# A change to a kernel

A Trainium2 kernel in raw Bass. Each change is traced through the code before it is run; then its result is given, and at the end why.

## The inputs

From the reference program:

~~~python
D_MODEL = 1024
BATCH = 1
SEQ = 512
DEPTH = 2
GRID_W = 64
CTX_LEN = 256
N_MIXERS = 2
N_CONV_LAYERS = (DEPTH + 1) // 2
N_NA_LAYERS = DEPTH // 2
CONV_WIDTH = 31
NA_HEADS = 16
NA_HEAD_DIM = D_MODEL // NA_HEADS
NA_KH = 8
NA_KW = 16
NA_KB_W = 2 * NA_KW
NA_NCB = GRID_W // NA_KW
D_FF = ((8 * D_MODEL // 3 + 127) // 128) * 128
FFN_CONV_WIDTH = 3
N_MOD = 6
RMS_EPS = 1e-6
LN_EPS = 1e-5
NEG_INF = -1e30
kernel_name = 'hybrid_conv_natten_dit_block'
_drawn_inputs = setup_inputs
def setup_inputs(seed: int = 0) -> dict:
    key = jax.random.key(seed)
    ks = iter(jax.random.split(key, 32))
    D, F = D_MODEL, D_FF
    def nrm(shape, s):
        return jax.random.normal(next(ks), shape, jnp.float32) * s
    def gain(shape):
        return 1.0 + nrm(shape, 0.05)
    return {
        'x': nrm((BATCH, SEQ, D), 1.0),
        'c': nrm((BATCH, D), 1.0),
        'ctx': nrm((BATCH, CTX_LEN, D), 1.0),
        'c_ctx': nrm((D,), 1.0),
        'mod_w': nrm((DEPTH, D, N_MOD * D), 0.5 * D ** -0.5),
        'mod_b': nrm((DEPTH, N_MOD * D), 0.02),
        'mix_pre_g': gain((DEPTH, D)),
        'mix_post_g': gain((DEPTH, D)),
        'ffn_pre_g': gain((DEPTH, D)),
        'ffn_post_g': gain((DEPTH, D)),
        'cv_w_pw1': nrm((N_CONV_LAYERS, D, 2 * D), D ** -0.5),
        'cv_b_pw1': nrm((N_CONV_LAYERS, 2 * D), 0.02),
        'cv_w_dw': nrm((N_CONV_LAYERS, CONV_WIDTH, D), CONV_WIDTH ** -0.5),
        'cv_b_dw': nrm((N_CONV_LAYERS, D), 0.02),
        'cv_ln_g': gain((N_CONV_LAYERS, D)),
        'cv_ln_b': nrm((N_CONV_LAYERS, D), 0.02),
        'cv_w_pw2': nrm((N_CONV_LAYERS, D, D), D ** -0.5),
        'cv_b_pw2': nrm((N_CONV_LAYERS, D), 0.02),
        'na_w_qkv': nrm((N_NA_LAYERS, D, 3 * D), D ** -0.5),
        'na_w_o': nrm((N_NA_LAYERS, D, D), D ** -0.5),
        'na_rpb': nrm((N_NA_LAYERS, NA_HEADS, 2 * NA_KH - 1, 2 * NA_KW - 1), 0.5),
        'ffn_w_up': nrm((DEPTH, D, 2 * F), D ** -0.5),
        'ffn_w_dw': nrm((DEPTH, FFN_CONV_WIDTH, F), FFN_CONV_WIDTH ** -0.5),
        'ffn_b_dw': nrm((DEPTH, F), 0.02),
        'ffn_w_down': nrm((DEPTH, F, D), F ** -0.5),
    }
def setup_inputs(seed=0):
    import zlib
    import numpy as np
    out = dict(_drawn_inputs(seed))
    spreads = {}
    factors = {'mix_pre_g': 2.71,
     'mix_post_g': 2.726,
     'ffn_post_g': 2.815,
     'cv_b_pw1': 8.0,
     'cv_b_dw': 3.941,
     'cv_ln_g': 2.868,
     'cv_ln_b': 7.479,
     'cv_b_pw2': 4.441,
     'ffn_b_dw': 7.896}
    for name, (base, spread) in spreads.items():
        noise = np.random.default_rng([zlib.crc32(name.encode()), seed]).standard_normal(out[name].shape)
        drawn = base * np.exp(spread * noise) if base else spread * noise
        out[name] = jnp.asarray(drawn.astype(out[name].dtype))
    for name, factor in factors.items():
        out[name] = (out[name] * factor).astype(out[name].dtype)
    return out
~~~

## The kernel

This version passes the check below. Parts that the changes do not touch are left out, as marked.

~~~python
from contextlib import ExitStack
import concourse.bass as bass
from concourse import mybir
F32 = mybir.dt.float32
F32R = mybir.dt.float32r
ALU = mybir.AluOpType
# ... lines 7 to 12 stand in the diff
LN_EPS = 1e-5
GRID_W, NA_KH, NA_KW = 64, 8, 16
KB_W = 2 * NA_KW
LAT, CTX = "lat", "ctx"
def col_starts():
    return [min(max(n * NA_KW - NA_KW // 2, 0), GRID_W - KB_W) for n in range(GRID_W // NA_KW)]
class Phase:
    def __init__(self, name, kind, side, iters, kts, src, ring=RING, lo="pool", acc_evacs=0, width=P):
        self.name, self.kind, self.side, self.iters, self.kts, self.src = name, kind, side, iters, kts, src
        self.ring, self.lo, self.acc_evacs = ring, lo, acc_evacs
        self.per, self.width = len(kts), width
        self.split = kind != "ada"
    def slot(self, j):
        return j % self.ring
def lay_out_counts(phases, evacs_before):
    blk = spl = 0
# ... lines 29 to 32 left out
    for ph in phases:
        ph.blk0, ph.spl0, ph.evac0 = blk, spl, evac
        ph.landed0, ph.user0, ph.reader0 = list(landed), list(user), list(reader)
# ... lines 36 to 46 left out
def build(nc, x, ctx, mod_w, cv_w_pw1, cv_w_pw2, na_w_qkv, na_w_o, ffn_w_up, ffn_w_down, na_rpb,
          vectors, ident_in, mask_in, out):
    L, D = x.shape
    C = ctx.shape[0]
    N = {LAT: L, CTX: C}
    KD = D // P
    F = ffn_w_down.shape[1]
    KF = F // P
    MOD = 6 * KD
    TAPS = vectors["cv_w_dw"].shape[0] // KD
    PADC = TAPS // 2
    HEAD_D = 64
    NB = GRID_W // NA_KW
    SCALE = HEAD_D ** -0.5
    RPB_ROWS, RPB_COLS = na_rpb.shape[2], na_rpb.shape[3]
    RPB_HEAD = RPB_ROWS * RPB_COLS
    HEADS = na_rpb.shape[1]
# ... lines 64 to 72 left out
    def w_cols(w, r0, kt, c, width=P):
        return w[r0:r0 + kt * P, ds(c, width)].rearrange("(k p) n -> p k n", p=P)
# ... lines 75 to 77 left out
    phases = {}
    def phase(name, kind, side, iters, kts, src, **kw):
        phases[name] = Phase(name, kind, side, iters, kts, src, **kw)
# ... lines 81 to 84 left out
    def add_pw1(name, side):
        phase(name, "glu", side, KD // 2, [KD] * 4,
              lambda it, j: w_cols(cv_w_pw1[0], 0, KD, it * (2 * P) + (j % 2) * D + (j // 2) * P),
              acc_evacs=2 * KD)
    def add_square(name, side, w):
        phase(name, "y", side, KD // 4, [KD] * 4,
              lambda it, j: w_cols(w, 0, KD, it * (4 * P) + j * P), acc_evacs=KD)
    def add_up(name, side, layer):
        phase(name, "up", side, KF // 2, [KD] * 4,
              lambda it, j: w_cols(ffn_w_up[layer], 0, KD, it * (2 * P) + (j % 2) * F + (j // 2) * P),
              acc_evacs=KF)
    def add_down(name, side, layer, lo="pool"):
        phase(name, "down", side, KD // 4, DOWN_K * 4,
              lambda it, j: w_cols(ffn_w_down[layer], DOWN_R[j % 3] * P, DOWN_K[j % 3],
                                   it * (4 * P) + (j // 3) * P), acc_evacs=KD, lo=lo)
    add_ada("ada0a", 0, 0, 2 * KD)
    add_pw1("pw1c", CTX)
    add_pw1("pw1l", LAT)
    add_ada("ada0b", 0, 2 * KD, 4 * KD)
    add_square("pw2c", CTX, cv_w_pw2[0])
    add_ada("ada1", 1, 0, 6 * KD)
    add_up("up0c", CTX, 0)
    add_square("pw2l", LAT, cv_w_pw2[0])
    add_down("down0c", CTX, 0)
# ... lines 109 to 115 stand in the diff
    INIT_EVACS = VT + 2 * KD
    order = list(phases.values())
    lay_out_counts(order, INIT_EVACS)
    following = {a.name: b for a, b in zip(order, order[1:])}
    stack = ExitStack()
    with stack:
        def sb(name, cols, dt=F32, on=stack):
            return on.enter_context(nc.sbuf_tensor(name, [P, cols], dt))
        def sem(name):
            return stack.enter_context(nc.semaphore(name))
        X = {LAT: sb("x_lat", KD * L), CTX: sb("x_ctx", KD * C)}
# ... lines 127 to 131 left out
        drv = sb("derived", 2 * 2 * 4 * KD)
        ident = sb("ident", P)
        ones = sb("ones", P)
        cond = sb("cond", 2 * KD)
        acc = {LAT: sb("feature_sum_lat", L), CTX: sb("feature_sum_ctx", C)}
        rowmax = [sb(f"row_max{i}", 1) for i in range(2)]
# ... lines 138 to 143 stand in the diff
            gate = [sb(f"gate{i}", L, on=g) for i in range(1)]
        with ExitStack() as g:
            sq = [sb(f"sq{i}", L, on=g) for i in range(2)]
        with ExitStack() as g:
            probs1, probsT1 = sb("probs1", 512, on=g), sb("probs_t1", 512, on=g)
        ada_row = [sb(f"ada_row{i}", P) for i in range(2)]
        keep = sb("scratch_room", 2 * L + 8)
        Hhi, Hlo, Yh, SQ = {}, {}, {}, {}
        for side in (LAT, CTX):
            with ExitStack() as g:
                Hhi[side] = sb(f"h_hi_{side}", KD * N[side], F32R, on=g)
                Hlo[side] = sb(f"h_lo_{side}", KD * N[side], F32R, on=g)
            with ExitStack() as g:
                Yh[side] = sb(f"y_{side}", KD * N[side], on=g)
                SQ[side] = sb(f"squares_{side}", KD * N[side], on=g)
            sb(f"h_room_{side}", 2 * KD * N[side])
        with ExitStack() as g:
            tok = sb("x_by_token", (L + C) // P * D, on=g)
            vec_rows = sb("vector_rows", VT * P, on=g)
            rpb_rows = sb("rpb_rows", RPB_HEAD, on=g)
            rpb_back = sb("rpb_backwards", RPB_HEAD, on=g)
        UW = {s: N[s] + 2 * PADC for s in N}
        with ExitStack() as g:
            U, V, Yb, Ghi, Glo = {}, {}, {}, {}, {}
# ... lines 168 to 173 left out
            with ExitStack() as h:
                U[CTX] = sb("u_ctx", KD * UW[CTX], on=h)
                V[CTX] = sb("v_ctx", KD * C, on=h)
                glu_a = [sb(f"glu_a{i}", L, on=h) for i in range(2)]
# ... lines 178 to 184 left out
        with ExitStack() as g:
# ... lines 186 to 191 left out
            bias = [sb(f"bias{i}", NB * 512, on=g) for i in range(2)]
# ... lines 193 to 202 left out
        bank = [stack.enter_context(nc.psum_tensor(f"bank{i}", [P, 512], F32)) for i in range(8)]
        STAT, RINV = bank[4], bank[6]
        SCORES = [[bank[5], bank[6]], [bank[0], bank[1]]]
        TURNED = [bank[7], bank[2]]
        ADA_T = [bank[5], bank[7]]
        table_dram = nc.dram_tensor("padded_rpb", (NA_KW + na_rpb.shape[1] * RPB_HEAD + NA_KW,), F32,
                                    kind="Internal").ap()
# ... lines 210 to 212 left out
        blk = sem("blk")
        evac = sem("evac")
        x_in, c_in, v_in, cst_in = sem("x_in"), sem("c_in"), sem("v_in"), sem("cst_in")
        rpb_in, pad_in, tab_in, mask_in_s = sem("rpb_in"), sem("pad_in"), sem("tab_in"), sem("mask_in")
        rpb_rev, rpb_out = sem("rpb_rev"), sem("rpb_out")
# ... lines 218 to 230 left out
        x_up = sem("x_up")
        y_sc = sem("y_sc")
        t_rdy = sem("t_rdy")
        h_hi = sem("h_hi")
        h_val = sem("h_val")
        h_lo = sem("h_lo")
# ... lines 237 to 242 stand in the diff
        gate_rdy = sem("gate_rdy")
        gate_t0 = sem("gate_t0")
        gate_cv = sem("gate_cv")
        gelu = sem("gelu")
        prod = sem("prod")
        g_hi = sem("g_hi")
        g_rdy = sem("g_rdy")
# ... lines 250 to 258 left out
        def vcol(name, i):
            return vec[:, ds(at[name] + i, 1)]
# ... lines 261 to 272 left out
        chains = {
# ... lines 274 to 285 left out
        for name, ch in chains.items():
# ... lines 287 to 301 left out
        def loop(eng, ph, body, cuts=(), hooks=None, inside=None):
            hooks, inside = hooks or {}, inside or {}
            edges = sorted({0, *cuts, ph.iters - 1, ph.iters})
            for a, b in zip(edges, edges[1:]):
# ... lines 306 to 311 left out
                else:
                    with eng.Fori(a, b) as it:
# ... lines 314 to 321 left out
        def _(sp):
            def load(ph, it, j, first):
                s = ph.slot(j)
                if first and j < ph.ring:
                    if ph.user0[s]:
                        who, n = ph.user0[s]
                        sp.wait_ge(w_lo if who == "lo" else blk, n)
                elif ph.split:
                    sp.wait_ge(w_lo, it * ph.per + (ph.spl0 + j - ph.ring + 1))
                else:
                    sp.wait_ge(blk, it * ph.per + (ph.blk0 + j - ph.ring + 1))
                kt = ph.kts[j]
                sp.dma_start(raw[s][:, 0:kt * ph.width].rearrange("p (k n) -> p k n", n=ph.width),
                             ph.src(it, j)).then_inc(w_in[s], 16)
# ... lines 336 to 351 stand in the diff
                        if ph.kind == "qkv" and j % 3 == 2:
                            tables(it, j // 3, first)
                body(0, True)
                if ph.iters > 2:
                    with sp.Fori(1, ph.iters) as it:
                        body(it, False)
                elif ph.iters == 2:
                    body(1, False)
            for j in range(L // P):
                for h in range(2):
                    sp.wait_ge(out_ev, h * 4 + j + 1)
                    sp.dma_start(out[j * P:(j + 1) * P, h * 512:(h + 1) * 512],
                                 final[:, j * D + h * 512:j * D + (h + 1) * 512]).then_inc(stored, 16)
            sp.wait_ge(stored, 16 * 2 * (L // P))
        @block.gpsimd
        def _(pool):
# ... lines 368 to 370 left out
            pool.memset(acc[CTX][:, 0:NA_KW], 0.0).then_inc(zeros_s, 1)
# ... lines 372 to 387 left out
            def lo_first(ph, prev):
                n = min(prev.ring, ph.ring) if prev.split and prev.lo == ph.lo else 0
                for j in range(n, ph.ring):
                    lo_of(ph, 0, j)
            def add_up(side, base, tile, src, waits):
                waits()
                pool.wait_ge(summed, tile + (base + 1))
                pool.tensor_tensor(acc[side][:, :], acc[side][:, :], src, ALU.add).then_inc(summed, 1)
            pool.wait_ge(evac, INIT_EVACS)
            pool.wait_ge(rpb_out, 16)
            for s in (LAT, CTX):
                pool.memset(U[s][:, :], 0.0).then_inc(glu, 1)
            pool.wait_ge(glu, 2)
            for name, prev in (("pw1c", "ada0a"), ("pw1l", "pw1c")):
                ph = phases[name]
                n, w = N[ph.side], UW[ph.side]
                g0 = 2 + (KD if name == "pw1l" else 0)
                lo_first(ph, phases[prev])
                def body(it, last):
                    for j in range(4):
                        if j % 2 == 1:
                            p = j // 2
                            pool.wait_ge(evac, it * 4 + (ph.evac0 + j + 1))
                            pool.tensor_tensor(U[ph.side][:, ds(it * (2 * w) + p * w + PADC, n)],
# ... lines 412 to 423 stand in the diff
                pool.wait_ge(stat, stat_read)
                pool.memset(acc[side][:, :], 0.0).then_inc(summed, 1)
                if ph.lo == "pool":
                    lo_first(ph, phases[prev])
                def body(it, last):
                    tiles = 0
                    for j in range(ph.per):
                        if ph.kind == "y" or j % 3 == 2:
                            t = tiles
                            add_up(side, base, it * 4 + t, sq[t % 2][:, 0:n],
# ... lines 434 to 438 left out
            def up_phase(name, prev):
                ph = phases[name]
                lo_first(ph, phases[prev])
                def body(it, last):
                    for j in range(ph.per):
                        lo_ahead(ph, it, j, last)
# ... lines 445 to 451 stand in the diff
            y_phase("down0c", "pw2l", chains["mix_c"].stat0 + 1)
            up_phase("up0l", "down0c")
            y_phase("down0l", "up0l", chains["mix_l"].stat0 + 1)
            ph = phases["qkv"]
            def head_bias(m, hp):
                if hp == 0:
                    pool.wait_ge(tab_in, m * 32 + 32)
                for n in range(NB):
                    run = table[0][:, hp * RUN:(hp + 1) * RUN]
                    rel = bass.AP(tensor=run.tensor, offset=run.offset + RUN - 1 - NA_KW - OFFS[n],
# ... lines 462 to 464 left out
                    ins = pool.tensor_tensor(
                        bias[hp][:, n * 512:n * 512 + 256].rearrange("p (k j) -> p k j", j=KB_W),
                        rel, mk, ALU.add)
                ins.then_inc(bias_rdy, 1)
            pool.wait_ge(blk, ph.blk0)
            for hp in range(2):
                pool.memset(bias[hp][:, :], 0.0).then_inc(bias_z, 1)
# ... lines 472 to 487 left out
            y_phase("down1", "up1", chains["att_l"].stat0 + 1)
        @block.scalar
        def _(act):
# ... lines 491 to 502 left out
            act.dma_start(tok[:, L // P * D:].rearrange("p (t d) -> p t d", d=D),
                          ctx.rearrange("(t p) d -> p t d", p=P)).then_inc(c_in, 16)
            act.dma_start(tok[:, 0:L // P * D].rearrange("p (t d) -> p t d", d=D),
                          x.rearrange("(t p) d -> p t d", p=P)).then_inc(x_in, 16)
            rpb_size = na_rpb.shape[1] * RPB_HEAD
            act.wait_ge(zeros_s, 1)
            for start in (0, NA_KW + rpb_size):
# ... lines 510 to 518 stand in the diff
                if first and j < ph.ring:
                    if ph.reader0[s]:
                        act.wait_ge(blk, ph.reader0[s])
                else:
                    act.wait_ge(blk, it * ph.per + (ph.blk0 + j - ph.ring + 1))
                act.activation(whi[s][:, 0:kt * P], raw[s][:, 0:kt * P], ACT.Copy).then_inc(w_hi, 1)
            def hi_ahead(ph, it, j, last):
                nj, nit, nph = j + ph.ring, it, ph
                if nj >= ph.per:
                    nj -= ph.per
                    if last:
                        nph, nit = following.get(ph.name), 0
                        if nph is None or not nph.split or nj >= nph.ring:
# ... lines 532 to 536 left out
            def hi_first(ph, prev):
                n = min(prev.ring, ph.ring) if prev.split else 0
                for j in range(n, ph.ring):
                    hi_of(ph, 0, j, True)
            def root(ch, stage, eps):
                act.wait_ge(stat, ch.stat0 + stage)
                act.activation(RINV[:, 0:ch.n], STAT[:, 0:ch.n], ACT.Sqrt, bias=eps,
                               scale=1.0 / D).then_inc(rms, 1)
            def square_of(ch, t, j):
                tile = ds(t * (2 * ch.n) + j * ch.n, ch.n)
# ... lines 547 to 550 left out
            def hi_h(ch, t, j):
                act.wait_ge(t_rdy, t * 2 + (ch.h0 + j + 1))
                tile = ds(t * (2 * ch.n) + j * ch.n, ch.n)
                act.activation(Hhi[ch.side][:, tile], SQ[ch.side][:, tile],
                               ACT.Identity, bias=mod[:, ds(t * 2 + (ch.pre[1] + j), 1)]).then_inc(h_hi, 1)
# ... lines 556 to 559 left out
                evs += 1
            act.wait_ge(evac, VT)
            act.activation(cond[:, :], vec[:, at["c"]:at["c"] + 2 * KD], ACT.Silu).then_inc(cond_s, 1)
            for side in (CTX, LAT):
                for k in range(KD):
                    act.wait_ge(turned, evs + 1)
# ... lines 566 to 571 stand in the diff
                    in_fori(square_of, chains[name])
            def glu_phase(name, prev):
# ... lines 574 to 580 stand in the diff
                        act.wait_ge(blk, it * 4 + (ph.blk0 + j + 1))
                        if j % 2 == 0:
                            act.wait_ge(glu, it * 2 + (g0 + p - 1))
                            act.activation(glu_a[p][:, 0:n], bank[j][:, 0:n], ACT.Identity,
                                           bias=vcol("cv_b_pw1", it * 2 + p)).then_inc(evac, 1)
                        else:
                            act.activation(glu_s[p][:, 0:n], bank[j][:, 0:n], ACT.Sigmoid,
                                           bias=vcol("cv_b_pw1", it * 2 + (KD + p))).then_inc(evac, 1)
                        hi_ahead(ph, it, j, last)
                loop(act, ph, body)
            def ada_phase(name, layer, m0, cuts=(), hooks=None):
                ph = phases[name]
                c0 = (layer * MOD + m0) // 4
                act.wait_ge(row_z, 2)
                def body(it, last):
                    for u in range(2):
                        act.wait_ge(blk, it * 8 + (ph.blk0 + 4 * u + 4))
                        for g in range(4):
                            r = slice(32 * g, 32 * g + 2)
                            ins = act.activation(ada_row[u][r, :], bank[u][r, 0:P], ACT.Copy)
                        ins.then_inc(row_out, 1)
                        act.wait_ge(ada_tr, it * 2 + (c0 + u + 1))
                        for i in range(4):
                            m = layer * MOD + m0 + 4 * u + i
                            cols = mod[:, ds(it * 8 + m, 2, step=2 * MOD)]
                            ins = act.activation(cols, ADA_T[u][:, 32 * i:32 * i + 2], ACT.Identity,
                                                 bias=vcol("mod_b", it * 8 + m))
                        ins.then_inc(ada_ev, 1)
                loop(act, ph, body, cuts, hooks)
            def ln_square(ch, t, j):
                i = 0 if ch.side == CTX else 1
                act.wait_ge(centred, t * 2 + (i * KD + j + 1))
                tile = ds(t * (2 * ch.n) + j * ch.n, ch.n)
                act.activation(SQ[ch.side][:, tile], V[ch.side][:, tile], ACT.Square).then_inc(x_sq, 1)
            def ln_silu(ch, t, j):
# ... lines 616 to 622 stand in the diff
                    for j in range(2):
                        f(ch, it - a, j)
                return step
            def in_fori(f, ch):
                with act.Fori(0, KD // 2) as t:
                    pairs_of(f, ch)(t)
            def y_phase(name, prev, steps=None):
                ph = phases[name]
                n, Y, q0 = N[ph.side], y_of[name], sum0[name]
                hi_first(ph, phases[prev])
                if ph.kind == "y" and prev.startswith("up"):
                    act.wait_ge(g_rdy, 1 + up_pairs0[prev] + KF)
                def body(it, last):
                    tiles = 0
                    for j in range(ph.per):
                        if ph.kind == "y" or j % 3 == 2:
                            t = tiles
                            tiles += 1
                            act.wait_ge(blk, it * ph.per + (ph.blk0 + j + 1))
                            act.wait_ge(summed, it * 4 + (q0 + t))
                            kw = {"bias": vcol("cv_b_pw2", it * 4 + t)} if name.startswith("pw2") else {}
# ... lines 644 to 650 left out
            def up_phase(name, prev, layer, cuts=(), hooks=None, inside=None):
                ph = phases[name]
                n, p0 = N[ph.side], up_pairs0[name]
                hi_first(ph, phases[prev])
                act.wait_ge(pads, 2 * (ups.index(name) + 1))
                def body(it, last):
                    for j in range(4):
                        p = j // 2
                        act.wait_ge(blk, it * 4 + (ph.blk0 + j + 1))
                        if j % 2 == 0:
                            act.wait_ge(gate_cv, it * 2 + (p0 + p + 1))
                            act.activation(gate_in[0][:, 1:n + 1], bank[j][:, 0:n], ACT.Copy).then_inc(gate_t0, 1)
                            act.wait_ge(g_rdy, it * 2 + (p0 + p + 1))
                            act.activation(gate[0][:, 0:n], bank[j][:, 0:n], ACT.Identity,
                                           bias=vcol("ffn_b_dw", it * 2 + (layer * KF + p)),
                                           scale=vcol("ffn_w_dw", it * 2 + ((layer * 3 + 1) * KF + p))
                                           ).then_inc(evac, 1)
                        else:
                            act.wait_ge(gate_cv, it * 2 + (p0 + p + 2))
# ... lines 670 to 673 left out
            def post_now(ch):
                root(ch, 1, RMS_EPS)
                if ch.pre:
                    in_fori(square_updated, ch)
            def pre_now(ch):
                root(ch, 2, RMS_EPS)
# ... lines 680 to 689 stand in the diff
                                                             in_fori(ln_silu, lc))})
            y_phase("pw2c", "ada0b")
            ada_phase("ada1", 1, 0, (1, 3, 4), {0: lambda: root(mc, 1, RMS_EPS),
                                             1: lambda: in_fori(square_updated, mc),
                                             3: lambda: root(mc, 2, RMS_EPS),
                                             4: lambda: in_fori(hi_h, mc)})
            up_phase("up0c", "ada1", 0, FFN_CUTS, {5: lambda: root(ll, 2, LN_EPS)},
                     {1: pairs_of(ln_square, ll, 1), 5: pairs_of(ln_silu, ll, 5)})
            y_phase("pw2l", "up0c")
            ml_steps = {(0, 2): [lambda: root(ml, 1, RMS_EPS)], (0, 11): [lambda: root(ml, 2, RMS_EPS)]}
            for k in range(KD // 2):
                ml_steps[0, 5 + k] = [lambda k=k: pairs_of(square_updated, ml)(k)]
                ml_steps[1, 3 + k] = [lambda k=k: pairs_of(hi_h, ml)(k)]
            y_phase("down0c", "pw2l", steps=ml_steps)
            up_phase("up0l", "down0c", 0, FFN_CUTS,
                     {1: lambda: root(fc, 1, RMS_EPS), 5: lambda: root(fc, 2, RMS_EPS)},
                     {1: pairs_of(square_updated, fc, 1), 5: pairs_of(hi_h, fc, 5)})
            y_phase("down0l", "up0l")
            act.wait_ge(blk, phases["qkv"].blk0)
# ... lines 709 to 713 left out
            def qkv_evac(m, q, b):
                act.wait_ge(blk, b(1))
# ... lines 716 to 719 left out
                act.wait_ge(blk, b(2))
                act.activation(kT[q][:, L:L + C], bank[2][:, 0:C], ACT.Copy).then_inc(kv_ev, 1)
                act.activation(kT[q][:, 0:L], bank[1][:, 0:L], ACT.Copy).then_inc(kv_ev, 1)
                yield 1
                act.wait_ge(blk, b(3))
# ... lines 725 to 779 left out
        def _(dve):
# ... lines 781 to 786 left out
            dve.memset(negmax[1][:, :], 0.0).then_inc(g_rdy, 1)
# ... lines 788 to 792 left out
            def gains(side, layer, kinds):
                for kind in kinds:
# ... lines 795 to 799 left out
                    dve.scalar_tensor_tensor(drv[:, d0:d0 + KD], mod[:, c0:c0 + KD],
                                             1.0 if kind in (0, 2) else 0.0, vec[:, v0:v0 + KD],
                                             ALU.add, ALU.mult).then_inc(mods, 1)
            dve.wait_ge(rpb_in, 16)
            dve.tensor_copy(rpb_back[0:HEADS, :], rpb_rows[0:HEADS, ::-1]).then_inc(rpb_rev, 1)
# ... lines 805 to 813 left out
            def update_pair(ch, t):
                n, s = ch.n, ch.side
                for j in range(2):
                    y = ch.Y[:, ds(t * (2 * n) + j * n, n)]
                    dve.scalar_tensor_tensor(y, y, drv[:, ds(t * 2 + (ch.gain + j), 1)], RINV[:, 0:n],
                                             ALU.mult, ALU.mult).then_inc(y_sc, 1)
                for j in range(2):
                    xk = X[s][:, ds(t * (2 * n) + j * n, n)]
                    dve.wait_ge(y_sc, t * 2 + (ch.up0 + j + 1))
                    dve.tensor_tensor(xk, xk, ch.Y[:, ds(t * (2 * n) + j * n, n)], ALU.add).then_inc(x_up, 1)
            def scale_pair(ch, t):
                n, s = ch.n, ch.side
                for j in range(2):
                    tile = ds(t * (2 * n) + j * n, n)
                    dve.scalar_tensor_tensor(SQ[s][:, tile], X[s][:, tile],
                                             drv[:, ds(t * 2 + (ch.pre[0] + j), 1)], RINV[:, 0:n],
                                             ALU.mult, ALU.mult).then_inc(t_rdy, 1)
            def lo_pair(ch, t):
                n, s = ch.n, ch.side
                for j in range(2):
                    tile = ds(t * (2 * n) + j * n, n)
                    dve.wait_ge(h_hi, t * 2 + (ch.h0 + j + 1))
                    dve.scalar_tensor_tensor(Hlo[s][:, tile], SQ[s][:, tile],
                                             mod[:, ds(t * 2 + (ch.pre[1] + j), 1)],
                                             Hhi[s][:, tile].bitcast(F32),
                                             ALU.add, ALU.subtract).then_inc(h_lo, 1)
# ... lines 840 to 842 left out
            def ln_centre_pair(ch, t):
                n, s = ch.n, ch.side
                for j in range(2):
                    v = V[s][:, ds(t * (2 * n) + j * n, n)]
                    dve.scalar_tensor_tensor(v, STAT[:, 0:n], -1.0 / D, v, ALU.mult, ALU.add).then_inc(centred, 1)
            def ln_scale_pair(ch, t):
                n, s = ch.n, ch.side
                for j in range(2):
                    v = V[s][:, ds(t * (2 * n) + j * n, n)]
                    dve.scalar_tensor_tensor(v, v, vcol("cv_ln_g", t * 2 + j), RINV[:, 0:n],
                                             ALU.mult, ALU.mult).then_inc(t_rdy, 1)
            def ln_lo_pair(ch, t):
                n, s = ch.n, ch.side
                i = 0 if s == CTX else 1
# ... lines 857 to 862 stand in the diff
                for f, ch in steps:
                    with dve.Fori(0, KD // 2) as t:
                        f(ch, t)
            def post_now(ch):
                recip(ch, 1)
                with dve.Fori(0, KD // 2) as t:
                    update_pair(ch, t)
            def pre_now(ch, stage=2):
                recip(ch, stage)
                in_fori((scale_pair, ch), (lo_pair, ch))
            pre_now(chains["in_c"], 1)
            pre_now(chains["in_l"], 1)
            def convolve(side, a, b):
                n, w = N[side], UW[side]
                g0, t0 = (2, 0) if side == CTX else (2 + KD, KD * (TAPS - 1))
                with dve.Fori(a, b) as t:
                    dve.wait_ge(glu, t * 2 + (g0 + 2))
                    for s in range(TAPS):
                        for j in range(2):
                            v = V[side][:, ds(t * (2 * n) + j * n, n)]
                            u = U[side][:, ds(t * (2 * w) + j * w + s, n)]
                            w_col = vcol("cv_w_dw", t * 2 + (s * KD + j))
                            if s == 0:
                                ins = dve.tensor_scalar(v, u, w_col, vcol("cv_b_dw", t * 2 + j), ALU.mult, ALU.add)
                            else:
                                dve.wait_ge(tap, t * (2 * (TAPS - 1)) + (t0 + 2 * s - 1 + j))
                                ins = dve.scalar_tensor_tensor(v, u, w_col, v, ALU.mult, ALU.add)
# ... lines 890 to 896 stand in the diff
            ln_first(lc, 0)
            in_fori((ln_centre_pair, lc))
            recip(lc, 1)
            in_fori((ln_scale_pair, lc), (ln_lo_pair, lc))
            convolve(LAT, 1, 2)
            dve.wait_ge(ada_ev, MOD // 4)
            for side in (CTX, LAT):
                for kind in (1, 2, 3):
                    gains(side, 0, (kind,))
            dve.wait_ge(mods, 8)
            mc, ml, fc, fl, al = (chains[k] for k in ("mix_c", "mix_l", "ffn_c", "ffn_l", "att_l"))
# ... lines 908 to 914 stand in the diff
                    gains(side, 1, (kind,))
            dve.wait_ge(mods, 16)
            def up_phase(name, layer, summed_before, cuts=(), hooks=None, inside=None):
                ph = phases[name]
                side, n, p0 = ph.side, N[ph.side], up_pairs0[name]
                dve.wait_ge(summed, summed_before)
                dve.memset(gate_in[0][:, 0:1], 0.0).then_inc(pads, 1)
                dve.memset(gate_in[0][:, n + 1:n + 2], 0.0).then_inc(pads, 1)
                dve.wait_ge(pads, 2 * (ups.index(name) + 1))
                def body(it, last):
                    for p in range(2):
                        gt = gate[0][:, 0:n]
                        m = it * 2 + p
                        dve.wait_ge(evac, it * 2 + (ph.evac0 + p + 1))
                        dve.scalar_tensor_tensor(gt, gate_in[0][:, 0:n], vcol("ffn_w_dw", m + layer * 3 * KF),
                                                 gt, ALU.mult, ALU.add).then_inc(tap, 1)
                        dve.wait_ge(tap, it * 2 + (2 * KD * (TAPS - 1) + p0 + p + 1))
                        dve.scalar_tensor_tensor(gt, gate_in[0][:, 2:n + 2],
                                                 vcol("ffn_w_dw", m + (layer * 3 + 2) * KF),
                                                 gt, ALU.mult, ALU.add).then_inc(gate_cv, 1)
                        dve.wait_ge(gelu, it * 2 + (p0 + p + 1))
                        dve.wait_ge(blk, it * 4 + (ph.blk0 + 2 * p + 2))
                        dve.tensor_tensor(gt, gt, bank[2 * p + 1][:, 0:n], ALU.mult).then_inc(prod, 1)
                        dve.wait_ge(prod, it * 2 + (2 + p0 + p + 1))
                        hi = Ghi[side][:, ds(it * (2 * n) + p * n, n)]
                        dve.tensor_copy(hi, gt).then_inc(g_hi, 1)
                        dve.wait_ge(g_hi, it * 2 + (p0 + p + 1))
                        dve.tensor_tensor(Glo[side][:, ds(it * (2 * n) + p * n, n)], gt, hi.bitcast(F32),
                                          ALU.subtract).then_inc(g_rdy, 1)
# ... lines 944 to 960 left out
            def take_max(i, t):
# ... lines 962 to 971 left out
                dve.tensor_scalar(negmax[par][:, :], rowmax[par][:, :], -1.0, None, ALU.mult).then_inc(s_neg, 1)
            def normalise(i, t):
# ... lines 974 to 977 left out
                dve.tensor_scalar(probs[par][:, :], probs[par][:, :], rowinv[par][:, :], None,
                                  ALU.mult).then_inc(p_nrm, 1)
# ... lines 980 to 1000 left out
        def _(pe):
# ... lines 1002 to 1014 left out
            for side, s, t0 in ((CTX, c_in, L // P), (LAT, x_in, 0)):
                pe.wait_ge(s, 16)
                for k in range(KD):
                    b = own_bank()
                    for t in range(N[side] // P):
                        ins = pe.transpose(b[:, t * P:(t + 1) * P],
                                           tok[:, (t0 + t) * D + k * P:(t0 + t) * D + (k + 1) * P], ident[:, :])
                    ins.then_inc(turned, 1)
                    evs += 1
            def ada_phase(name, layer, m0, cuts=(), hooks=None):
# ... lines 1025 to 1027 left out
                def body(it, last):
                    for u in range(2):
                        for b in range(4):
                            j = 4 * u + b
                            s = ph.slot(j)
                            pe.wait_ge(w_in[s], it * 32 + (ph.landed0[s] + 16 * (j // ph.ring + 1)))
                            for i in range(2):
                                k = 2 * b + i
                                for g in range(4):
                                    c = i * CHUNK + g * P
                                    ins = pe.matmul(bank[u][32 * g:32 * g + 2, 0:P], cond[:, k:2 * KD:KD],
                                                    raw[s][:, c:c + P], start=(k == 0), stop=(k == KD - 1))
                            ins.then_inc(blk, 1)
# ... lines 1041 to 1043 left out
            def products(b, n, s, kts, hi, lo, k0, first, last, ready=None):
                for k in range(kts):
# ... lines 1046 to 1051 left out
                    ins = pe.matmul(b, wlo[s][:, w], hi[:, a], start=False, stop=(last and k == kts - 1))
# ... lines 1053 to 1055 left out
            def linear(name, ready, cuts=(), hooks=None):
# ... lines 1057 to 1059 left out
                def body(it, last):
                    for j in range(4):
# ... lines 1062 to 1066 left out
                        else:
                            pe.wait_ge(evac, it * 4 + (ph.evac0 + j - 3))
                            if name == "pw2l" and j % 2 == 1:
                                pe.wait_ge(prod, 2 + KF - 1 + j // 2)
                        at_first = isinstance(it, int) and (it, j) == (0, 0)
                        products(bank[j][:, 0:n], n, ph.slot(j), KD, hi, lo, 0, True, True,
                                 ready if at_first else None).then_inc(blk, 1)
                loop(pe, ph, body, (1, *cuts), hooks)
            def down(name, pairs0, steps=None):
# ... lines 1076 to 1078 left out
                def body(it, last):
                    for j in range(ph.per):
# ... lines 1081 to 1084 left out
                        products(bank[t][:, 0:n], n, ph.slot(j), DOWN_K[part], Ghi[ph.side], Glo[ph.side],
                                 DOWN_R[part], part == 0, part == 2,
                                 (g_rdy, 1 + pairs0) if (it, t) == (0, 0) else None).then_inc(blk, 1)
# ... lines 1088 to 1093 left out
            def stat_squares(ch):
                for k in range(KD):
                    pe.wait_ge(x_sq, ch.sq0 + k + 1)
                    ins = pe.matmul(STAT[:, 0:ch.n], ones[:, :], SQ[ch.side][:, k * ch.n:(k + 1) * ch.n],
                                    start=(k == 0), stop=(k == KD - 1))
                ins.then_inc(stat, 1)
# ... lines 1100 to 1131 left out
            def qkv_products(it, mj, first=False):
# ... lines 1133 to 1140 left out
                products(b0[0][:, 0:n1], n1, s[0], KD, Hhi[LAT], Hlo[LAT], 0, True, True,
                         ready).then_inc(blk, 1)
# ... lines 1143 to 1145 left out
                products(b0[2][:, 0:n2], n2, s[1], KD, Hhi[CTX], Hlo[CTX], 0, True, True).then_inc(blk, 1)
# ... lines 1147 to 1149 left out
                products(b0[2][:, n2:2 * n2], n2, s[2], KD, Hhi[CTX], Hlo[CTX], 0, True, True).then_inc(blk, 1)
            def turn_v(m, q, b):
# ... lines 1152 to 1156 left out
                for i in range(4 if b < 2 else 2):
                    ins = pe.transpose(bank[7][:, i * P:(i + 1) * P],
                                       vT[q][:, (4 * b + i) * P:(4 * b + i + 1) * P], ident[:, :])
                ins.then_inc(vt_tr, 1)
            def score(m, q, n, products_ahead=True):
# ... lines 1162 to 1165 left out
                for part in range(2):
                    for h in range(2):
# ... lines 1168 to 1171 left out
                        ins = pe.matmul(SCORES[n % 2][h][:, part * C:(part + 1) * C],
                                        qT[q][rows_, n * P:(n + 1) * P], keys, start=True, stop=True)
                        if part:
                            ins.then_inc(s_rdy, 1)
            def turn_p(m, t, products_ahead):
# ... lines 1177 to 1181 left out
                for i in range(4):
                    ins = pe.transpose(TURNED[t % 2][:, i * P:(i + 1) * P], probs[t % 2][:, i * P:(i + 1) * P],
                                       ident[:, :])
                ins.then_inc(pt_tr, 1)
            def weighted(m, q, n):
# ... lines 1187 to 1189 left out
                for i in range(4):
                    c = 2 * n + i if i < 2 else 2 * NB + i - 2
                    for h in range(2):
                        ins = pe.matmul(bank[4][h * HEAD_D:(h + 1) * HEAD_D, n * P:(n + 1) * P],
                                        vtok[q][:, c * P + h * HEAD_D:c * P + (h + 1) * HEAD_D],
                                        probsT[h][:, i * P:(i + 1) * P], start=(i == 0), stop=(i == 3))
                        if i == 3:
                            ins.then_inc(pv, 1)
# ... lines 1198 to 1228 left out
            for i in range(8):
                h, j = i // 4, i % 4
                pe.wait_ge(x_up, fin.up0 + 4 * (h + 1))
                pe.wait_ge(evac, phases["down1"].evac0 + KD)
                if i >= 4:
                    pe.wait_ge(out_ev, i - 3)
                for k in range(4):
                    kk = 4 * h + k
                    ins = pe.transpose(bank[i % 4][:, k * P:(k + 1) * P],
                                       X[LAT][:, kk * L + j * P:kk * L + (j + 1) * P], ident[:, :])
                ins.then_inc(out_tr, 1)
# ... lines 1240 to 1242 left out
def kernel(**inputs):
# ... lines 1244 to 1248 left out
    def give(name, a):
        arrays[f"in_{name}"] = a
        return nc.dram_tensor(f"in_{name}", a.shape, F32, kind="ExternalInput").ap()
# ... lines 1252 to 1271 left out
~~~

## The check

Each version is built for the chip and then run in the instruction-level simulator with its race detector on. The run must end, and the outputs must be finite and agree with the reference within bounds. A version can fail by a data race, a semaphore race, a deadlock, NaN or inf, wrong values, a read of memory that it has not written, or a refusal by the build. The simulator fills memory that was never written with NaN and refuses most reads of bytes that still belong to an earlier tile.

## Change 1, to the kernel above

~~~diff
--- before.py
+++ after.py
@@ -7,6 +7,7 @@
 ACT = mybir.ActivationFunctionType
 ds = bass.ds
 P = 128
+POOL_CONV = 2
 RING = 4
 NEG_INF = -1e30
 RMS_EPS = 1e-6
@@ -109,7 +110,7 @@
     add_up("up0l", LAT, 0)
     add_down("down0l", LAT, 0)
     phase("qkv", "qkv", LAT, KD // 2, [KD] * 6,
-          lambda it, j: w_cols(na_w_qkv[0], 0, KD, it * (2 * P) + (j % 3) * D + (j // 3) * P), ring=2)
+          lambda it, j: w_cols(na_w_qkv[0], 0, KD, it * (2 * P) + (j % 3) * D + (j // 3) * P), ring=3)
     add_square("o", LAT, na_w_o[0])
     add_up("up1", LAT, 1)
     add_down("down1", LAT, 1)
@@ -138,6 +139,7 @@
         negmax = [sb(f"neg_max{i}", 1) for i in range(2)]
         rowsum = [sb(f"row_sum{i}", 1) for i in range(2)]
         spacer, negmax_credit = sb("spacer", 1), sb("credit", 1)
+        pool_spacer = sb("pool_spacer", 1)
         rowinv = [sb(f"row_inv{i}", 1) for i in range(2)]
         with ExitStack() as g:
             gate_in = [sb(f"gate_in{i}", L + 2, on=g) for i in range(1)]
@@ -237,6 +239,8 @@
         glu = sem("glu")
         tap = sem("tap")
         conv = sem("conv")
+        pool_conv = sem("pool_conv")
+        pool_tap = sem("pool_tap")
         centred = sem("centred")
         summed = sem("summed")
         pads = sem("pads")
@@ -336,16 +340,16 @@
             def tables(it, j, first):
                 if not (first and j == 0):
                     sp.wait_ge(bias_rdy, it * 4 + 2 * j)
+                else:
+                    sp.wait_ge(rpb_out, 16)
+                    sp.wait_ge(pad_in, 32)
+                    sp.wait_ge(g_rdy, 1 + 2 * KF)
+                    sp.wait_ge(blk, phases["qkv"].blk0)
                 for hp in range(2):
                     src = bass.AP(tensor=table_dram.tensor, offset=it * (4 * RPB_HEAD) + (2 * j + hp) * RPB_HEAD,
                                   ap=[[RPB_COLS, P // NA_KW], [1, NA_KW], [1, RUN]])
                     sp.dma_start(table[0][:, hp * RUN:(hp + 1) * RUN], src).then_inc(tab_in, 16)
             for ph in order:
-                if ph.kind == "qkv":
-                    sp.wait_ge(rpb_out, 16)
-                    sp.wait_ge(pad_in, 32)
-                    sp.wait_ge(g_rdy, 1 + 2 * KF)
-                    sp.wait_ge(blk, ph.blk0)
                 def body(it, first):
                     for j in range(ph.per):
                         load(ph, it, j, first)
@@ -412,12 +416,37 @@
                                                glu_a[p][:, 0:n], glu_s[p][:, 0:n], ALU.mult).then_inc(glu, 1)
                         lo_ahead(ph, it, j, last)
                 loop(pool, ph, body)
+            taps_done = 0
+            def convolve(m):
+                nonlocal taps_done
+                w = UW[LAT]
+                v = V[LAT][:, m * L:(m + 1) * L]
+                for s in range(TAPS):
+                    u = U[LAT][:, m * w + s:m * w + s + L]
+                    if s == 0:
+                        pool.tensor_scalar(v, u, vcol("cv_w_dw", m), vcol("cv_b_dw", m), ALU.mult,
+                                           ALU.add).then_inc(pool_tap, 1)
+                        taps_done += 1
+                        continue
+                    scaled = glu_a[s % 2][:, 0:L]
+                    pool.tensor_scalar(scaled, u, vcol("cv_w_dw", s * KD + m), 1.0, ALU.mult,
+                                       ALU.mult).then_inc(pool_tap, 1)
+                    pool.wait_ge(pool_tap, taps_done + 1)
+                    ins = pool.tensor_tensor(v, v, scaled, ALU.add)
+                    ins.then_inc(pool_tap, 1)
+                    taps_done += 2
+                pool.wait_ge(pool_tap, taps_done)
+                pool.memset(pool_spacer[:, :], 0.0).then_inc(pool_conv, 1)
             def conv_sums(side, name, c0):
                 base = sum0[name]
                 pool.memset(acc[side][:, :], 0.0).then_inc(summed, 1)
-                with pool.Fori(0, KD) as m:
+                by_dve = KD if side == CTX else KD - POOL_CONV
+                with pool.Fori(0, by_dve) as m:
                     add_up(side, base, m, V[side][:, ds(m * N[side], N[side])],
                            lambda: pool.wait_ge(conv, m + (c0 + 1)))
+                for m in range(by_dve, KD):
+                    add_up(side, base, m, V[side][:, m * N[side]:(m + 1) * N[side]],
+                           lambda: pool.wait_ge(pool_conv, m - by_dve + 1))
             def y_phase(name, prev, stat_read):
                 ph = phases[name]
                 side, n, base = ph.side, N[ph.side], sum0[name]
@@ -445,7 +474,9 @@
                 loop(pool, ph, body)
             pool.wait_ge(pad_in, 32)
             conv_sums(CTX, "conv_c", 0)
+            convolve(KD - 2)
             y_phase("pw2c", "ada0b", chains["ln_c"].stat0 + 1)
+            convolve(KD - 1)
             conv_sums(LAT, "conv_l", KD)
             up_phase("up0c", "ada1")
             y_phase("pw2l", "up0c", chains["ln_l"].stat0 + 1)
@@ -510,9 +541,6 @@
                 act.dma_start(table_dram[start:start + NA_KW].rearrange("(a n) -> a n", a=1),
                               acc[CTX][0:1, 0:NA_KW]).then_inc(pad_in, 16)
             act.dma_start(rpb_rows[0:HEADS, :], na_rpb[0].rearrange("h a b -> h (a b)")).then_inc(rpb_in, 16)
-            act.wait_ge(rpb_rev, 1)
-            act.dma_start(table_dram[NA_KW:NA_KW + rpb_size].rearrange("(h n) -> h n", n=RPB_HEAD),
-                          rpb_back[0:HEADS, :]).then_inc(rpb_out, 16)
             def hi_of(ph, it, j, first):
                 s, kt = ph.slot(j), ph.kts[j]
                 act.wait_ge(w_in[s], it * (16 * ph.per // ph.ring) + (ph.landed0[s] + 16 * (j // ph.ring + 1)))
@@ -566,6 +594,9 @@
                     act.activation(X[side][:, k * N[side]:(k + 1) * N[side]], bank[evs % 4][:, 0:N[side]],
                                    ACT.Copy).then_inc(evac, 1)
                     evs += 1
+            act.wait_ge(rpb_rev, 1)
+            act.dma_start(table_dram[NA_KW:NA_KW + rpb_size].rearrange("(h n) -> h n", n=RPB_HEAD),
+                          rpb_back[0:HEADS, :]).then_inc(rpb_out, 16)
             def input_squares():
                 act.wait_ge(evac, INIT_EVACS)
                 for name in ("in_c", "in_l"):
@@ -574,7 +605,8 @@
                 ph = phases[name]
                 n = N[ph.side]
                 g0 = 2 + (KD if name == "pw1l" else 0)
-                hi_first(ph, phases[prev])
+                if prev:
+                    hi_first(ph, phases[prev])
                 def body(it, last):
                     for j in range(4):
                         p = j // 2
@@ -616,7 +648,6 @@
                 act.wait_ge(t_rdy, t * 2 + (ch.h0 + j + 1))
                 bcol = vcol("cv_ln_b", t * 2 + j)
                 tile = ds(t * (2 * ch.n) + j * ch.n, ch.n)
-                act.activation(Hhi[ch.side][:, tile], V[ch.side][:, tile], ACT.Silu, bias=bcol).then_inc(h_hi, 1)
                 act.activation(V[ch.side][:, tile], V[ch.side][:, tile], ACT.Silu, bias=bcol).then_inc(h_val, 1)
             def pairs_of(f, ch, a=0):
                 def step(it):
@@ -680,10 +711,12 @@
                 in_fori(hi_h, ch)
             mc, ll, ml, fc, fl, al = (chains[k] for k in ("mix_c", "ln_l", "mix_l", "ffn_c", "ffn_l", "att_l"))
             ada_phase("ada0a", 0, 0, hooks={1: input_squares})
-            for name in ("in_c", "in_l"):
-                root(chains[name], 1, RMS_EPS)
-                in_fori(hi_h, chains[name])
-            glu_phase("pw1c", "ada0a")
+            root(chains["in_c"], 1, RMS_EPS)
+            in_fori(hi_h, chains["in_c"])
+            hi_first(phases["pw1c"], phases["ada0a"])
+            root(chains["in_l"], 1, RMS_EPS)
+            in_fori(hi_h, chains["in_l"])
+            glu_phase("pw1c", None)
             glu_phase("pw1l", "pw1c")
             lc = chains["ln_c"]
             ada_phase("ada0b", 0, 2 * KD, (2,), {2: lambda: (in_fori(ln_square, lc), root(lc, 2, LN_EPS),
@@ -857,6 +890,10 @@
                 for j in range(2):
                     tile = ds(t * (2 * n) + j * n, n)
                     dve.wait_ge(h_val, t * 2 + (i * KD + j + 1))
+                    dve.tensor_copy(Hhi[s][:, tile], V[s][:, tile]).then_inc(h_hi, 1)
+                for j in range(2):
+                    tile = ds(t * (2 * n) + j * n, n)
+                    dve.wait_ge(h_hi, t * 2 + (ch.h0 + j + 1))
                     dve.tensor_tensor(Hlo[s][:, tile], V[s][:, tile], Hhi[s][:, tile].bitcast(F32),
                                       ALU.subtract).then_inc(h_lo, 1)
             def in_fori(*steps):
@@ -890,7 +927,7 @@
                             ins.then_inc(conv if s == TAPS - 1 else tap, 1)
             def ln_first(ch, i):
                 dve.wait_ge(stat, ch.stat0 + 1)
-                dve.wait_ge(conv, KD + 2 if i == 0 else 2 * KD)
+                dve.wait_ge(conv, KD + 2 if i == 0 else 2 * KD - POOL_CONV)
             convolve(CTX, 0, KD // 2)
             lc, ll = chains["ln_c"], chains["ln_l"]
             convolve(LAT, 0, 1)
@@ -908,7 +945,7 @@
             post_now(mc)
             convolve(LAT, 2, 3)
             pre_now(mc)
-            convolve(LAT, 3, 4)
+            dve.wait_ge(pool_conv, POOL_CONV)
             dve.wait_ge(ada_ev, 2 * MOD // 4)
             for side in (CTX, LAT):
                 for kind in (0, 1, 2, 3):
~~~

### Trace

1. Hunks in diff order.
- `POOL_CONV = 2` is added.
- `qkv` goes to `ring=3`.
- A tile `pool_spacer` [P,1] and semaphores `pool_conv`, `pool_tap` are added.
- SP moves four waits from before the qkv phase into `tables`, in the `first and j == 0` case.
- Pool gains `convolve(m)`, using `U[LAT]`, `V[LAT]`, `glu_a`, `pool_tap`, `pool_conv`. `conv_sums` splits into 6 tiles from DVE and 2 from Pool for LAT.
- Pool calls `convolve(6)` before `y_phase("pw2c")` and `convolve(7)` after it.
- Act issues the padded-table DMA (`rpb_out`) after the X evacuations.
- `glu_phase` makes `hi_first` optional, and `hi_first` for pw1c moves between the in_c and in_l chains.
- `ln_silu` loses its `Hhi` write. `ln_lo_pair` makes it with `tensor_copy` and `h_hi`.
- `ln_first` waits `2 * KD - POOL_CONV`.
- DVE's `convolve(LAT, 3, 4)` becomes `wait_ge(pool_conv, POOL_CONV)`.

2. SP waits. The removed block held rpb_out 16, pad_in 32, g_rdy 1+2*KF and blk blk0. All four stand in the new `else`, before the first table DMA at j=2 of trip 0. Only the weight loads at j=0..2 now go earlier, and each still waits through `load` on `w_lo` or `blk`. The PE and Pool qkv slot lines are left out, so ring 3 cannot be followed there. On Act, `16 * 6 // 3` = 32 per trip matches two loads per slot.

3. Pool taps, by hand. TAPS=31. With s=0: one increment, taps_done=1. With s=1: the scale makes 2, `wait_ge(pool_tap, 2)` is met, the add makes 3. With s=2: the scale makes 4, and wait 4 covers the s=1 add. With s=30: the scale makes 60, wait 60, the add makes 61. The last wait is 61, then the spacer memset raises `pool_conv` to 1. The second call runs 62 to 122. No wait is out of reach.

4. Can the scratch be overwritten while it is read? The scale at s=3 writes `glu_a[1]`, read by the add at s=1, which the wait for 4 has already covered. Act's last `glu_a` writes were for pw1l, and Pool consumed those under its evac waits. DVE's later writes into anything placed over this group come after `wait_ge(pool_conv, 2)`.

5. Is `U[LAT]` complete when Pool reads tile 6? Pool wrote it itself. The `conv_sums(CTX)` adds between them wait on `summed` from later Pool instructions. Each Pool instruction's increment needs all eight cores, and each core takes its instructions in order, so those waits cover the earlier products. Columns reach 7*542 + 30 + 512 = 4336 = 8*542, inside the tile. The operands are SBUF only, legal for GpSimd, and `vec` is complete by `wait_ge(evac, INIT_EVACS)`.

6. `conv` counts. DVE raises it twice per trip: CTX 8, LAT 3 trips give 6, total 14. `ln_first` asks 16 - 2 = 14. `conv_sums(LAT)` asks m + 9 for m=0..5, so 14 at most. The two Pool tiles ask `pool_conv` 1 and 2. These match.

7. `tap` counts. Within `convolve` on DVE, `ins.then_inc(conv if s == TAPS - 1 else tap, 1)` raises `tap` for s=0..29 with two j: 60 per trip. CTX runs 4 trips: 240, which agrees with LAT's base `KD * (TAPS - 1)` = 8*30 = 240. LAT now runs trips 0, 1 and 2 only: 180. The total is 420; it was 480 with the removed trip 3. Are the LAT trips' own waits still met? Trip 2, s=1, j=0 waits 120 + 240 + 1 = 361, and 240 + 120 + 2 = 362 increments precede it, so yes.

8. Who else waits on `tap`? DVE's `up_phase`: `dve.wait_ge(tap, it * 2 + (2 * KD * (TAPS - 1) + p0 + p + 1))`. This line is not in any hunk. In up0c, the first up phase, with it=0, p=0 and p0=0, it asks 481. The only new increment before it is that trip's own `gt` instruction with `.then_inc(tap, 1)`, giving 421.

9. Can another source supply the missing 60? Pool's taps go to the new `pool_tap`. The `convolve` bases, 0 for CTX and 240 for LAT, show that nothing else is counted before or between those trips. The later increments of `tap` stand after the blocked wait in DVE's own stream. So DVE stops at 421 against 481. `gate_cv` is then never raised for the first gate. Act needs `gate_cv` at `it * 2 + (p0 + p + 2)` for its Gelu, so Act stops; PE and Pool follow through `evac`, `g_rdy` and the later sums. Every schedule ends there.

10. Does something earlier fail? `h_hi` now has DVE increments for the ln chains and Act increments for the others. Act's `hi_h` for mix_c waits `t_rdy`, raised by DVE after its ln_c copies. DVE's `lo_pair` for mix_c waits `h_hi` before the ln_l copies. The increments are therefore ordered between the engines. The copies read `V` after `h_val`, and `Hlo` waits `h_hi` for the copies. No fault here.

11. Moved Act work. `rpb_rev` depends on `rpb_in` alone, issued earlier on Act, so the later wait closes. Pool still waits `rpb_out` before it clears `U`. `hi_first` for pw1c needs landed weights only, and `root` for in_l keeps its order after in_c. DVE's `pool_conv` wait of 2 comes after `pre_now(mc)`, which needs pw2c's sums; Pool does those before `convolve(7)` and nothing in `convolve` waits on DVE. There is no cycle before up0c.

12. Weighing. The certain fault is the stale constant `2 * KD * (TAPS - 1)` in DVE's `up_phase`: 481 wanted, 421 reachable. No earlier race is found in the printed lines; the unseen qkv lines lie after the stop. The forecast is that the run hangs in up0c.

Verdict before the run: it deadlocks (chance of passing: 2 in 100).

### Result

The version deadlocked.

~~~text
DeadlockException: Deadlock detected!
simulate(): machine quiescent with 8 timeline(s) still parked — deadlock:
  Core 0: DVE waits for an instruction of its own.
  The program has branches, so an instruction said to be still to come may never run.
  Core 0: DVE is stuck at I-6578 (TensorScalarPtr, kernel.py:969): tap (Sem138) is 421 and must be >= 481. DVE I-6587 (TensorScalarPtr, kernel.py:966) would add 1, but comes 5 instructions after this wait, on the same engine; 22 more instructions would add to it.
  Core 0: PE is stuck at I-9986 (RegisterAlu, just before kernel.py:1087): w_lo (Sem105) is 45 and must be >= 46. PL I-1252 (TensorTensor, kernel.py:379) adds 1 on each pass of its loop, and PL is stuck in that loop at I-1256; 125 more instructions would add to it.
  Core 0: SP is stuck at I-14832 (FusedRegOps, just before kernel.py:338): w_lo (Sem105) is 45 and must be >= 46. PL I-1252 (TensorTensor, kernel.py:379) adds 1 on each pass of its loop, and PL is stuck in that loop at I-1256; 125 more instructions would add to it.
  Core 0: PL is stuck at I-1256 (TensorTensor, kernel.py:379): w_hi (Sem104) is 45 and must be >= 46. ACT I-2832 (Activation, kernel.py:552) would add 1, but comes 2 instructions after I-2829, where ACT is stuck; 148 more instructions would add to it.
  Core 0: ACT is stuck at I-2829 (Activation, kernel.py:701): gate_cv (Sem147) is 1 and must be >= 2. DVE I-6578 (TensorScalarPtr, kernel.py:969) would add 1, but DVE is stuck at it; 23 more instructi
~~~

## Trying a fix

Steps 7 to 9 found it: `tap` (Sem138) at 421 against 481 is the first wait in `up_phase` of up0c. Its base still counts 16 convolved tiles; DVE now does `2 * KD - POOL_CONV` = 14. PE, SP, PL and ACT are stuck behind it.

~~~diff
--- before.py
+++ after.py
@@ -966,5 +966,5 @@
                         dve.scalar_tensor_tensor(gt, gate_in[0][:, 0:n], vcol("ffn_w_dw", m + layer * 3 * KF),
                                                  gt, ALU.mult, ALU.add).then_inc(tap, 1)
-                        dve.wait_ge(tap, it * 2 + (2 * KD * (TAPS - 1) + p0 + p + 1))
+                        dve.wait_ge(tap, it * 2 + ((2 * KD - POOL_CONV) * (TAPS - 1) + p0 + p + 1))
                         dve.scalar_tensor_tensor(gt, gate_in[0][:, 2:n + 2],
                                                  vcol("ffn_w_dw", m + (layer * 3 + 2) * KF),
~~~

The base becomes 14 * 30 = 420, so the first gate waits for 421, which its own preceding product supplies; later gates and the other up phases keep the same offset through `p0`. The wait is still exact, so it covers the in-place read of `gt`. No space is added. The remaining risk is what the stop hid: the ln_l chain with its `h_hi` copies, and qkv with `ring=3`, whose slot lines are partly left out. Chance of passing: 82 in 100.

The patched version passed the check.

The run passed, so the new base is reachable and no second fault showed; the patched version was not run on a chip. The patch cures the fault and gives up nothing, and no other printed wait needs the same change. "the first wait in `up_phase`" is false: the waits on `summed`, `pads` and `evac` come earlier, and it is the first on `tap`. The values of `p0` come from `up_pairs0`, whose definition is left out; the 481 in the message fits 0 for up0c, and the passing run bears out the others. No run tested the other hunks alone.

## Why change 1 failed

A semaphore wait must name a count that the program can still reach; this rule comes from the code's own counting. Before the change, the trip `convolve(LAT, 3, 4)` supplied the last 60 increments, so the old base was exact. A chip would hang too, though this was not run; the Trainium skill's page on debugging hangs lists unsatisfiable semaphore waits as a cause.

The trace in hindsight. The forecast was right, and steps 7 and 8 decided it.

Step 9 is false where it says "PE and Pool follow through `evac`, `g_rdy` and the later sums": PE is stuck on `w_lo` at 45 against 46, and Pool on `w_hi` at 45 against 46. Its ACT stop, `gate_cv` 1 against 2, is right.

Step 4 rests on a left-out layout for what lies over `glu_a`. Step 11's claim that `hi_first` needs landed weights only rests on the left-out `reader0` values. The patched version leaves `convolve`, the `h_hi` copies and the moved table waits as they are, so the check finds no fault in them.

To carry over. When a change moves some of an engine's loop trips to another engine with its own semaphore, recount every later wait on the old semaphore, including constants in phases the diff does not touch.
